# A change to a kernel

A Trainium2 kernel in raw Bass. Each change is traced through the code before it is run; then its result is given, and at the end why.

## The inputs

From the reference program:

~~~python
D_MODEL = 1024
BATCH = 1
SEQ = 1024
DEPTH = 2
HEAD_DIM = 64
ROPE_THETA = 10000.0
RMS_EPS = 1e-6
MIX_HALF = D_MODEL // 2
A_HEADS = MIX_HALF // HEAD_DIM
A_KV_HEADS = 2
IDX_HEADS = 8
IDX_DIM = 64
DSA_TOPK = 256
Q_BLOCK = 128
B_HEAD_DIM = 128
B_HEADS = MIX_HALF // B_HEAD_DIM
B_CHUNK = 64
C_WIDTH = MIX_HALF
C_BLOCKS = 8
C_BLOCK_W = C_WIDTH // C_BLOCKS
CONV_WIDTH = 4
RG_C = 8.0
D_HEADS = MIX_HALF // HEAD_DIM
D_KV_HEADS = 2
WINDOW = 128
MLP_HIDDEN = 4 * D_MODEL
N_EVEN = (DEPTH + 1) // 2
N_ODD = DEPTH // 2
EVEN_SPLITS = (A_HEADS * HEAD_DIM, A_KV_HEADS * HEAD_DIM, A_KV_HEADS * HEAD_DIM,
               IDX_HEADS * IDX_DIM, IDX_DIM, IDX_HEADS,
               MIX_HALF, MIX_HALF, MIX_HALF, MIX_HALF)
ODD_SPLITS = (C_WIDTH, C_WIDTH, D_HEADS * HEAD_DIM, D_KV_HEADS * HEAD_DIM, D_KV_HEADS * HEAD_DIM)
kernel_name = 'hybrid_dsa_hgrn2_rglru_swa_trunk'
~~~

The reference program's inputs, by name, type and shape:

~~~text
x: float32 [1, 1024, 1024]
positions: int32 [1, 1024]
norm_mix_g: float32 [2, 1024]
norm_mlp_g: float32 [2, 1024]
even_w_in: float32 [1, 1024, 3400]
even_w_out: float32 [1, 1024, 1024]
a_q_norm_g: float32 [1, 64]
a_k_norm_g: float32 [1, 64]
b_lb_logits: float32 [2, 512]
b_out_norm_g: float32 [1, 128]
odd_w_in: float32 [1, 1024, 1792]
odd_w_out: float32 [1, 1024, 1024]
c_conv_w: float32 [1, 4, 512]
c_conv_b: float32 [1, 512]
c_rgate_w: float32 [1, 8, 64, 64]
c_rgate_b: float32 [1, 512]
c_igate_w: float32 [1, 8, 64, 64]
c_igate_b: float32 [1, 512]
c_lambda: float32 [1, 512]
d_q_norm_g: float32 [1, 64]
d_k_norm_g: float32 [1, 64]
d_sinks: float32 [1, 8]
mlp_w_up: float32 [2, 1024, 4096]
mlp_w_down: float32 [2, 4096, 1024]
~~~

## The kernel

This version passes the check below. Parts that the changes do not touch are left out, as marked.

~~~python
from contextlib import ExitStack
import math
import numpy as np
import concourse.bass as bass
from concourse import mybir
ALU = mybir.AluOpType
ACT = mybir.ActivationFunctionType
AX_X = mybir.AxisListType.X
F32 = mybir.dt.float32
F32R = mybir.dt.float32r
BF16 = mybir.dt.bfloat16
F16 = mybir.dt.float16
I32 = mybir.dt.int32
I8 = mybir.dt.int8
P = 128
S = 1024
D = 1024
T = S // P
KC = D // P
HT = S // 2
HID = 4 * D
HD = 64
# ... lines 23 to 32 left out
R_GMIX, R_GMLP, R_CONVB, R_RB, R_IB, R_LAM, R_CONVW, R_LB, R_GB, R_AQ, R_AK, R_DQ, R_DK = (
# ... lines 34 to 37 left out
        self.engine, self.semaphore, self.value = engine, semaphore, 0
# ... lines 39 to 45 left out
    def link(self, instruction):
        self.wait(self.mark(instruction))
def build(nc, a, inv_freq, out, stop=None):
    with ExitStack() as ctx:
        base = (nc.sbuf_base + 31) // 32 * 32
        KB = 1024
        def at(name, off, shape, dt=F32):
            return nc.alloc_sbuf_tensor_at(name, shape, dt, offset=base + off)
        def sem(name):
            return ctx.enter_context(nc.semaphore(name))
        R_H, R_WH, R_WL, R_RAW, R_X, R_U, R_C = 0, 64 * KB, 96 * KB, 128 * KB, 136 * KB, 168 * KB, 200 * KB
        M1, M2 = R_WH + 16 * KB, R_WL + 16 * KB
# ... lines 58 to 70 left out
        xn = const("xn", 1024)
        ident, head_ones, rot = const("ident", 128), const("head_ones", 128), const("rot", 128)
        lmask = at("lmask", co[0], [P, 7, P], I8)
        cbias = const("cbias", 256)
# ... lines 75 to 77 left out
        epsc, onec = const("epsc", 1), const("onec", 1)
# ... lines 79 to 82 left out
        rq = const("rq", 64)
# ... lines 84 to 90 left out
        SCOFF = [0, 128]
        for q in range(2, T + 1):
            SCOFF.append(SCOFF[-1] + q * P)
        score = at("score", R_X, [P, SCOFF[T]])
        kT = at("kT", R_X + 18 * KB, [P, S])
        va = at("va", R_X + 22 * KB, [P, T, P])
        ikT = at("ikT", R_X + 26 * KB, [P, S])
        tmpB = at("tmpB", R_X + 26 * KB, [P, 2, HT])
        so = [R_X + 30 * KB]
# ... lines 100 to 107 left out
        iqT = at("iqT", R_U + 16 * KB, [P, 4, S])
        kf = at("kf", R_U + 16 * KB, [P, 4, S])
        cosT = at("cosT", M1, [P, S])
        sinT = at("sinT", M1 + 4 * KB, [P, S])
        rl = at("rl", M1 + 8 * KB, [P, 2, HT])
        bT = at("bT", M1, [P, 4, S])
        qf = at("qf", M2, [P, 4, S])
        vtmp = at("vtmp", M2 + 12 * KB, [P, HT])
        xg = at("xg", M2, [P, 2, HT])
        sq = at("sq", M2 + 4 * KB, [P, 2, HT])
# ... lines 118 to 125 stand in the diff
        PTHb = at("PTHb", M1, [P, 3, 512], F32R)
        PTLb = at("PTLb", M1 + 6 * KB, [P, 3, 512], F32R)
        qH0 = at("qH0", M1 + 12 * KB, [P, 2, 4, P], F32R)
        qL0 = at("qL0", R_U, [P, 4, S], F32R)
        kH0 = at("kH0", R_C, [P, S], F32R)
        kv0 = at("kv0", R_X + 18 * KB, [P, 3 * S + HD], F32R)
        kL0 = kv0[:, 0:S]
        vL0, vH0 = (kv0[:, i * S:(i + 1) * S].rearrange("p (t c) -> p t c", t=T) for i in (1, 2))
        vL0w, vH0w = (kv0[:, i * S - HD:(i + 1) * S + HD] for i in (1, 2))
        vB = at("vB", R_X, [P, T, 512])
        sbg = at("sbg", R_X + 16 * KB, [P, 4, S])
# ... lines 137 to 143 left out
        ek = at("ek", R_C, [P, 512])
        qe = at("qe", R_C + 2 * KB, [P, 512])
        oc = at("oc", R_U, [P, 4, S])
        dqT = at("dqT", R_U + 16 * KB, [P, 4, S])
        aa, th, ii, rc = (at(n, R_U + (16 + 4 * i) * KB, [P, S]) for i, n in enumerate(("aa", "th", "ii", "rc")))
        gel = at("gel", M1 + 8 * KB, [P, 2, S])
        dkT = at("dkT", M2 + 12 * KB, [P, S])
        dv = at("dv", M1 + 12 * KB, [P, T, P])
        xpad = at("xpad", M2, [P, S + 8])
        xc = at("xc", M2 + 4128, [P, S])
# ... lines 154 to 167 left out
        ps = ctx.enter_context(nc.psum_tensor("ps", [P, 8, 512], F32))
# ... lines 169 to 195 left out
        def slot_of(n):
            if n < U_OUT0:
                return n % 4
            if n < U_MIX1:
                return (n - U_OUT0) % 8
            if n < U_OUT1:
                return (n - U_MIX1) % 4
            return (n - U_OUT1) % 8
        def before_in_slot(n):
            for m in range(n - 1, -1, -1):
                if slot_of(m) == slot_of(n):
# ... lines 207 to 217 left out
        raw_landed = [sem("raw_landed0"), sem("raw_landed1")]
        w_hi_ready, w_ready = sem("w_hi_ready"), sem("w_ready")
        x_landed = [sem(f"x_landed{t}") for t in range(T)]
        own_act, own_dve, own_pool = sem("own_act"), sem("own_dve"), sem("own_pool")
        (const_landed, cs_saved, cs_landed, consts_built, tables_arg, tables_ready, ct_turned, ct_ready, small_arg,
         small_exp, n_sd, n_xn, n_turned, n_hi, n_lo, proj_done, proj_free, down_done, x_added, u_hi_ready, u_squared, u_ready,
         rot_done, rot_read, rope_done, sq_used, sdq_ready, sdk_ready, rq_ready, iw_turned, iw_ready, ik_copied,
         v_turned, v_ready, sc_done, sc_read, sc_added, topk_done, iw_rounded, blanks_ready, vb_saved, lf_ready, b_ready, hb_landed,
         masks_ready, gw_zero, gw_landed, conv_done, gate_done, gate_read, a_ready, frac_ready, root_ready, oc_ready,
         oc_hi, oc_lo, out_saved) = (sem(n) for n in (
             "const_landed cs_saved cs_landed consts_built tables_arg tables_ready ct_turned ct_ready small_arg "
             "small_exp n_sd n_xn n_turned n_hi n_lo proj_done proj_free down_done x_added u_hi_ready u_squared u_ready "
             "rot_done rot_read rope_done sq_used sdq_ready sdk_ready rq_ready iw_turned iw_ready ik_copied "
# ... lines 231 to 237 stand in the diff
            "p_turned", "pt_hi", "pt_lo", "pv_done", "o_hi", "o_lo")} for l in range(2)]
        hg = {n: sem("hg_" + n) for n in (
            "diff", "exp", "prod", "att", "att_read", "kl_arg", "kl_exp", "kl", "kl_turned", "klT", "qe_exp", "qe",
            "last_exp", "o", "o_sq", "o_ss", "o_sd", "o_norm", "o_turned", "o_full", "o_hi", "o_lo", "s_done",
            "s_ready", "q_moved", "b_moved")}
# ... lines 243 to 265 left out
        ROPE0 = [(k, j, hf) for k, j, _ in MIX0 if k in ("iq", "ik", "aq", "ak") for hf in range(2)]
        ROPE1 = [(k, j, hf) for k, j, _ in MIX1 if k in ("dq", "dk") for hf in range(2)]
        def rope_index(layer, kind, j, hf):
            return ROPE0.index((kind, j, hf)) if layer == 0 else len(ROPE0) + ROPE1.index((kind, j, hf))
        def sq_index(layer, kind, j, hf):
            order = [r for r in (ROPE0, ROPE1)[layer] if r[0] in ("aq", "ak", "dq", "dk")]
            return 10 * layer + order.index((kind, j, hf))
        def unit_used(n):
# ... lines 274 to 280 left out
            if n < U_OUT1:
                return proj_done, H_MIX1 + 2 * (n - U_MIX1) + 2
            if n < U_MLP1:
                return down_done, G_OUT1 + 16
# ... lines 285 to 290 stand in the diff
                   for g in range(0, len(kb), 2)] for l in range(2)]
        def groups_of(layer, m):
            return [i for i, g in enumerate(GROUPS[layer]) if g[0] == m]
        def groups_to(layer, m):
            return sum(g[0] < m for g in GROUPS[layer])
        def output_halves(layer, u):
            q, kv = divmod(u, 2)
            k0 = 4 * layer + 2 * kv
            for par in range(2):
                part = slice(par * HD, par * HD + HD)
                src = ps[part, 6 + kv, par * 2 * P:(par + 1) * 2 * P].rearrange("p (k c) -> p k c", k=2)
                yield part, (slice(k0, k0 + 2), slice(q * P, (q + 1) * P)), src
        @block.sync
        def _(sp):
            def load_unit(n, pieces):
                if n >= 2:
                    sp.wait_ge(w_ready, n - 1)
                dst = w_raw[:, n % 2, :].rearrange("p (k c) -> p k c", k=KC)
                for where, src in pieces:
                    d = dst[:, :, where] if where is not None else w_raw[:, n % 2, :]
# ... lines 311 to 322 left out
            for r, n in ((R_AQ, "a_q_norm_g"), (R_AK, "a_k_norm_g"), (R_DQ, "d_q_norm_g"), (R_DK, "d_k_norm_g")):
                sp.dma_start(crow[r:r + 1, :].rearrange("p (t c) -> p t c", t=2),
                             a[n].unsqueeze(1).to_broadcast((1, 2, HD))).then_inc(const_landed, 16)
# ... lines 326 to 328 left out
            for n, (_, _, pieces) in enumerate(MIX0):
                load_unit(n, pieces)
                if n == 3:
                    sp.wait_ge(tables_ready, 2)
                    sp.dma_start(scr_cs[:, 0, :], cosT[:]).then_inc(cs_saved, 16)
                    sp.dma_start(scr_cs[:, 1, :], sinT[:]).then_inc(cs_saved, 16)
# ... lines 335 to 337 left out
            def load_mlp(first, layer):
                up = a["mlp_w_up"][layer].rearrange("(k p) c -> p k c", p=P)
                with sp.Fori(0, MLP_ITERS) as i:
                    for j in range(8):
                        n = first + j
                        sp.wait_ge(w_ready, 8 * i + n - 1)
                        if j < 4:
                            dst = w_raw[:, n % 2, :].rearrange("p (k c) -> p k c", k=KC)
                            src = up[:, :, bass.ds((4 * i + j) * P, P)]
                        else:
                            dst = w_raw[:, n % 2, :]
                            src = a["mlp_w_down"][layer, bass.ds((4 * i + j - 4) * P, P), :]
                        sp.dma_start(dst, src).then_inc(raw_landed[n % 2], 16)
            load_out(U_OUT0, a["even_w_out"])
            load_mlp(U_MLP0, 0)
            for n, (_, _, pieces) in enumerate(MIX1):
                load_unit(U_MIX1 + n, pieces)
                if n == 1:
                    sp.wait_ge(gw_zero, 1)
                    for i, w in enumerate(("c_rgate_w", "c_igate_w")):
                        blocks = a[w][0].rearrange("(n two) c d -> two c n d", two=2)
                        for par in range(2):
                            rows_ = slice(par * HD, par * HD + HD)
                            sp.dma_start(gw[rows_, 4 * i:4 * i + 4, rows_], blocks[par]).then_inc(gw_landed, 16)
# ... lines 362 to 368 left out
        def _(pool):
# ... lines 370 to 387 left out
            def split_low(n):
                k = slot_of(n)
                pool.wait_ge(w_hi_ready, n + 1)
                g.tensor_tensor(w_lo[:, k, :], w_raw[:, n % 2, :], w_hi[:, k, :].bitcast(F32),
                                ALU.subtract).then_inc(w_ready, 1)
# ... lines 393 to 395 left out
            def split_mlp(first, group0):
                with pool.Fori(0, MLP_ITERS) as i:
                    for j in range(8):
# ... lines 399 to 406 left out
                        g.tensor_tensor(w_lo[:, j, :], w_raw[:, n % 2, :], w_hi[:, j, :].bitcast(F32),
                                        ALU.subtract).then_inc(w_ready, 1)
# ... lines 409 to 421 left out
            for l in range(7):
                B = 1 << l
# ... lines 424 to 431 left out
            for n in range(7 * T):
                c, l = divmod(n, 7)
                tk, B = slice(c * P, (c + 1) * P), 1 << l
# ... lines 435 to 442 left out
                if l == L_KL_PROD:
                    pool.wait_ge(hg["kl_exp"], c + 1)
                    g.tensor_tensor(heads(ek[:]), heads(ek[:]), kf[:, :, tk], ALU.mult).then_inc(hg["kl"], 1)
                if l == L_QE_PROD:
                    pool.wait_ge(hg["qe_exp"], c + 1)
                    g.tensor_tensor(heads(qe[:]), heads(qe[:]), qh[:, :, tk], ALU.mult).then_inc(hg["qe"], 1)
# ... lines 449 to 462 left out
            pool.wait_ge(sq_used, 20)
# ... lines 464 to 474 left out
        GAIN = [R_GMIX, R_GMLP, R_GMIX + 8, R_GMLP + 8]
        XN = [[xn, xn2], [xn, xn2], [xn], [xn, xn2]]
        @block.scalar
        def _(act):
            own = Count(act, own_act)
            s = nc.scalar
            def norm(phase):
                def high(t):
                    for b in range(2):
                        act.wait_ge(n_turned, phase * 16 + 2 * t + b + 1)
                        for k in range(4):
                            kc = 4 * b + k
                            ins = s.activation(h_hi[:, kc, t * P:(t + 1) * P],
                                               ps[:, (2 * t + b) % 4, k * P:(k + 1) * P], ACT.Identity,
                                               scale=cT[:, GAIN[phase] + kc:GAIN[phase] + kc + 1])
# ... lines 490 to 501 left out
            s.activation(cT[:], ps[:, 7, 0:N_ROWS], ACT.Copy).then_inc(ct_ready, 1)
# ... lines 503 to 505 left out
            s.activation(sinT[:], ang[:], ACT.Sin).then_inc(tables_ready, 1)
            s.activation(cosT[:], kk[:], ACT.Sin).then_inc(tables_ready, 1)
            norm(0)
            def rope_part(layer, kind, j, hf, p):
                r = rope_index(layer, kind, j, hf)
                act.wait_ge(proj_done, p + 1)
                if r >= 2:
                    act.wait_ge(rope_done, r - 1)
                src = ps[:, p % 4, :]
                gain = {"aq": R_AQ, "ak": R_AK, "dq": R_DQ, "dk": R_DK}.get(kind)
                if gain is None:
                    s.activation(xg[:, r % 2, :], src, ACT.Copy).then_inc(proj_free, 1)
                else:
                    q = sq_index(layer, kind, j, hf)
                    s.activation(xg[:, r % 2, :], src, ACT.Identity, scale=cT[:, gain:gain + 1])
                    if q >= 2:
                        act.wait_ge(sq_used, q - 1)
                    s.activation(sq[:, q % 2, :], src, ACT.Square).then_inc(proj_free, 1)
            def key_root(layer, hf):
# ... lines 525 to 534 stand in the diff
                act.wait_ge(v_turned, i + 1)
                s.activation(dst, ps[:, 5, :].rearrange("p (t c) -> p t c", t=4), ACT.Copy).then_inc(v_ready, 1)
            def attention(layer, Q, QH, K, KH, V, VH, L, PTH):
                A, R = att[layer], PTH.shape[1]
                def query_high(q):
                    if q >= 2:
                        act.wait_ge(A["qk_done"], 8 * (q - 1))
                    s.activation(QH[:, q % 2], Q[:, :, q * P:(q + 1) * P], ACT.Copy).then_inc(A["q_hi"], 1)
                def probabilities(n):
# ... lines 544 to 548 left out
                    bias = negm[:, n % 4:n % 4 + 1]
                    if layer == 1:
                        s.activation(es[:, n % 4:n % 4 + 1], sinkb[:, h:h + 1], ACT.Exp, bias=bias)
                    s.activation(L[:, n % 4, 0:w], L[:, n % 4, 0:w], ACT.Exp, bias=bias,
                                 accum_out=rows[:, n % 4:n % 4 + 1]).then_inc(A["p_ready"], 1)
                def turned_high(g):
# ... lines 555 to 559 left out
                    s.activation(PTH[:, g % R, 0:w], ps[:, 4 + g % 2, 0:w], ACT.Copy).then_inc(A["pt_hi"], 1)
                s.activation(KH[:], K[:], ACT.Copy).then_inc(A["k_hi"], 1)
                query_high(0)
                s.activation(VH, V[:], ACT.Copy).then_inc(A["v_hi"], 1)
                for m in range(N_PAIRS + 2):
# ... lines 565 to 575 left out
                    if m % 2 == 1 and m >= 3:
                        u = (m - 3) // 2
                        act.wait_ge(A["pv_done"], groups_to(layer, 2 * u + 2))
                        for part, dst, src in output_halves(layer, u):
                            ins = s.activation(h_hi[part, dst[0], dst[1]], src, ACT.Copy)
                        ins.then_inc(A["o_hi"], 1)
            def mlp(h0, g0, layer):
                with act.Fori(0, MLP_ITERS) as i:
                    for p in range(2 * MLP_GROUP):
                        j, hf = divmod(p, 2)
                        act.wait_ge(proj_done, 8 * i + (h0 + p + 1))
                        act.wait_ge(down_done, 16 * i + (g0 - 16 + 8 * (hf + 1)))
                        if p >= 2:
                            act.wait_ge(u_ready, 8 * i + (64 * layer + p - 1))
                        s.activation(ub[:, p % 2, :], ps[:, (h0 + p) % 4, :], ACT.Relu).then_inc(proj_free, 1)
                        act.wait_ge(proj_free, 8 * i + (h0 + p + 1))
# ... lines 592 to 608 stand in the diff
                                     ps[:, 6, :].rearrange("p (t c) -> p t c", t=4)[:, :, HD:HD + 8], ACT.Copy,
# ... lines 610 to 633 stand in the diff
            nb = 0
            for kind, j, _ in MIX0[11:]:
                for hf in range(2):
                    tk = slice(hf * HT, (hf + 1) * HT)
                    src = ps[:, p % 4, :]
# ... lines 639 to 649 left out
                    if kind == "bq":
                        s.activation(qf[:, j, tk], src, ACT.Silu).then_inc(proj_free, 1)
                    if kind == "bf":
                        s.activation(kf[:, j, tk], src, ACT.Sigmoid).then_inc(proj_free, 1)
                        act.wait_ge(proj_free, p + 1)
                        own.link(s.activation(bT[:, j, tk], kf[:, j, tk], ACT.Identity, scale=oml[:, j:j + 1],
                                              bias=lb[:, j:j + 1]))
                        own.link(s.activation(kf[:, j, tk], bT[:, j, tk], ACT.Identity, scale=-1.0, bias=onec[:]))
                    if kind == "bg":
# ... lines 659 to 664 left out
                        act.dma_start(scr_g[:, j, tk], tmpB[:, hf, :]).then_inc(sg_saved[hf], 16)
# ... lines 666 to 680 left out
            s.activation(kv0[:, 3 * S:], iw[:], ACT.Copy).then_inc(iw_rounded, 1)
# ... lines 682 to 685 left out
            for n in range(HG_SLOTS):
                c, l = divmod(n, 7)
                if c < T:
                    tk, B = slice(c * P, (c + 1) * P), 1 << l
                    e = cl[:, n % RING, :].rearrange("p (b j) -> p b j", j=2 * B)
                    act.wait_ge(hg["diff"], n + 1)
                    s.activation(e[:, :, 0:B], e[:, :, 0:B], ACT.Exp, scale=-1.0).then_inc(hg["exp"], 1)
                    s.activation(e[:, :, B:2 * B], e[:, :, B:2 * B], ACT.Exp).then_inc(hg["exp"], 1)
                    if l == L_KL_EXP:
                        act.wait_ge(hg["kl_arg"], c + 1)
                        s.activation(ek[:], ek[:], ACT.Exp, scale=-1.0).then_inc(hg["kl_exp"], 1)
                    if l == L_QE_EXP:
                        if c:
                            act.wait_ge(hg["o"], c)
                        s.activation(heads(qe[:]), bh[:, :, tk], ACT.Exp).then_inc(hg["qe_exp"], 1)
# ... lines 701 to 704 left out
                    if l == L_KL_COPY:
# ... lines 706 to 708 left out
                        s.activation(klT[:], ps[:, 4, :], ACT.Copy).then_inc(hg["klT"], 1)
# ... lines 710 to 721 left out
                if d is not None:
                    act.wait_ge(hg["o_full"], d + 1)
                    s.activation(h_hi[:, 4:8, d * P:(d + 1) * P], heads(vB[:, d, :]), ACT.Copy).then_inc(hg["o_hi"], 1)
# ... lines 725 to 732 left out
            act.dma_start(sinT[:], scr_cs[:, 1, :]).then_inc(cs_landed, 16)
            def gates(j):
# ... lines 735 to 737 left out
                s.activation(rr[:], ps[:, 4:6, :].rearrange("p b c -> p (b c)"), ACT.Sigmoid,
                             bias=cT[:, R_RB + j:R_RB + j + 1]).then_inc(gate_read, 1)
                s.activation(ii[:], ps[:, 6:8, :].rearrange("p b c -> p (b c)"), ACT.Sigmoid,
                             bias=cT[:, R_IB + j:R_IB + j + 1]).then_inc(gate_read, 1)
                act.wait_ge(gate_read, 2 * j + 1)
                s.activation(aa[:], rr[:], ACT.Exp, scale=sp_neg[:, j:j + 1]).then_inc(a_ready, 1)
                s.activation(th[:], rr[:], ACT.Tanh, scale=sp_pos[:, j:j + 1]).then_inc(a_ready, 1)
            def root(j):
                act.wait_ge(frac_ready, j + 1)
                s.activation(th[:], th[:], ACT.Sqrt, scale=2.0).then_inc(root_ready, 1)
            p = H_MIX1
            for kind, j, _ in MIX1:
                for hf in range(2):
                    tk = slice(hf * HT, (hf + 1) * HT)
                    src = ps[:, p % 4, :]
                    if kind == "cg":
# ... lines 754 to 756 left out
                        s.activation(gel[:, j % 2, tk], src, ACT.Gelu_apprx_tanh).then_inc(proj_free, 1)
                        if hf == 1 and j >= 1:
                            gates(j - 1)
                    elif kind == "cx":
# ... lines 761 to 763 left out
                        s.activation(xpad[:, 3 + hf * HT:3 + (hf + 1) * HT], src, ACT.Copy).then_inc(proj_free, 1)
# ... lines 765 to 768 left out
                        nv += 1
                    else:
                        if kind == "dq" and j == 0 and hf == 0:
                            gates(3)
                            root(3)
# ... lines 774 to 782 stand in the diff
            act.wait_ge(oc_lo, 4)
            act.wait_ge(rope_done, len(ROPE0) + len(ROPE1))
            attention(1, dqT, qH1, dkT, kH1, dv, vH1, Ld, PTHd)
            norm(3)
            mlp(H_MLP1, G_MLP1, 1)
        @block.vector
        def _(dve):
            own = Count(dve, own_dve)
            v = nc.vector
            def norm_tile(phase, t):
# ... lines 793 to 795 left out
                own.link(v.reciprocal(rstd[:, t:t + 1], sd[:, t:t + 1]))
# ... lines 797 to 799 left out
            def norm_low(phase, t):
                for b in range(2):
                    dve.wait_ge(n_hi, 16 * phase + 2 * t + b + 1)
                    for k in range(4):
                        kc = 4 * b + k
                        dst = slice(t * P, (t + 1) * P)
                        ins = v.scalar_tensor_tensor(
                            out=h_lo[:, kc, dst], in0=ps[:, (2 * t + b) % 4, k * P:(k + 1) * P],
                            scalar=cT[:, GAIN[phase] + kc:GAIN[phase] + kc + 1],
                            in1=h_hi[:, kc, dst].bitcast(F32), op0=ALU.mult, op1=ALU.subtract)
                    ins.then_inc(n_lo, 1)
            def add_bank(g, i, t, hf, first_x=None):
# ... lines 812 to 814 left out
                dst = x[:, t, hf * HT:(hf + 1) * HT]
                v.tensor_tensor(dst, ps[:, 4 + g % 4, :], dst, ALU.add).then_inc(x_added, 1)
# ... lines 817 to 848 left out
            link(v.reciprocal(sm[:, 4:8], sm[:, 4:8]))
# ... lines 850 to 852 left out
            link(v.reciprocal(sm[:, 12:16], sm[:, 12:16]))
# ... lines 854 to 868 left out
            def rotate(layer, kind, j, hf):
                r = rope_index(layer, kind, j, hf)
                tk = slice(hf * HT, (hf + 1) * HT)
                b = r % 2
# ... lines 873 to 887 stand in the diff
            def query_scale(layer):
                dve.wait_ge(sdq_ready, layer + 1)
                link(v.reciprocal(rq[:], rq[:]))
# ... lines 891 to 914 stand in the diff
                if h == 0:
                    v.tensor_scalar(dst, rl[:, n % 2, 0:w], iw[:, 8 * q:8 * q + 1], None, ALU.mult) \
                        .then_inc(sc_added, 1)
                else:
                    dve.wait_ge(sc_added, n)
                    v.scalar_tensor_tensor(out=dst, in0=rl[:, n % 2, 0:w], scalar=iw[:, 8 * q + h:8 * q + h + 1],
                                           in1=dst, op0=ALU.mult, op1=ALU.add).then_inc(sc_added, 1)
                if h == NH - 1 and (q * P) // 512 == bk:
# ... lines 923 to 928 stand in the diff
            marks = [0, 0]
            def count(n, q, level, op, dst):
                w = (q + 1) * P
                own.wait(marks[n % 2])
                marks[n % 2] = own.mark(v.tensor_scalar(cdump[:, n % 2, 0:w], block_of(q), level, 0.0, op, ALU.add,
                                                        accum_out=dst))
# ... lines 935 to 951 left out
            for bit in range(30, -1, -1):
                for gi, (g0, g1) in enumerate(groups):
# ... lines 954 to 985 left out
            def log_decay(i):
                h, c = i // T, i % T
                part = bh[:, h, c * P:(c + 1) * P]
# ... lines 989 to 992 left out
            def attention(layer, Q, QH, QL, K, KH, KL, V, VH, VL, L, PTH, PTL, bias_of):
                A, R = att[layer], PTH.shape[1]
                nbank = [0]
                def query_low(q):
                    part = slice(q * P, (q + 1) * P)
# ... lines 998 to 1025 left out
                def scale(n):
# ... lines 1027 to 1037 left out
                def turned_low(g):
# ... lines 1039 to 1043 left out
                    v.tensor_tensor(PTL[:, g % R, 0:w], ps[:, 4 + g % 2, 0:w], PTH[:, g % R, 0:w].bitcast(F32),
                                    ALU.subtract).then_inc(A["pt_lo"], 1)
                dve.wait_ge(A["k_hi"], 1)
                v.tensor_tensor(KL, K[:], KH[:].bitcast(F32), ALU.subtract).then_inc(A["k_lo"], 1)
                query_low(0)
                dve.wait_ge(A["v_hi"], 1)
                v.tensor_tensor(VL, V[:], VH.bitcast(F32), ALU.subtract).then_inc(A["v_lo"], 1)
# ... lines 1051 to 1077 left out
            for n in range(HG_SLOTS):
                c, l = divmod(n, 7)
                if c < T:
                    tk, B = slice(c * P, (c + 1) * P), 1 << l
# ... lines 1082 to 1086 left out
                    v.tensor_tensor(cl[:, n % RING, :].rearrange("p (h b j) -> p h b j", h=4, j=2 * B), bb, ref,
                                    ALU.subtract).then_inc(hg["diff"], 1)
                    if l == L_KL_ARG:
# ... lines 1090 to 1092 left out
                        v.tensor_tensor(heads(ek[:]), bh[:, :, tk], last, ALU.subtract).then_inc(hg["kl_arg"], 1)
# ... lines 1094 to 1148 left out
            def mlp_body(i8, i16, h0, g0, layer, last=None):
                for p in range(2 * MLP_GROUP):
# ... lines 1151 to 1155 left out
                    dst = slice(hf * HT, (hf + 1) * HT)
# ... lines 1157 to 1207 left out
            for j in range(4):
                dve.wait_ge(oc_hi, j + 1)
                v.tensor_tensor(h_lo[:, j, :], oc[:, j, :], h_hi[:, j, :].bitcast(F32), ALU.subtract) \
                    .then_inc(oc_lo, 1)
            dve.wait_ge(rope_done, len(ROPE0) + len(ROPE1))
            dve.wait_ge(consts_built, 2)
            dve.wait_ge(oc_lo, 4)
            for c in (0, HD + 2 * S):
                v.tensor_copy(kv1[:, c:c + HD], onec[:].to_broadcast((P, HD))).then_inc(blanks_ready, 1)
            attention(1, dqT, qH1, qL1, dkT, kH1, kL1[:], dv, vH1, vL1, Ld, PTHd, PTLd, lambda q: cbias[:, (P if q == 0 else 0):2 * P])
# ... lines 1218 to 1222 left out
        def _(pe):
            t_ = nc.tensor
            def turn(phase, t):
# ... lines 1226 to 1228 left out
                for b in range(2):
                    if t >= 2:
                        pe.wait_ge(n_lo, 16 * phase + 2 * (t - 2) + b + 1)
                    for k in range(4):
                        ins = t_.transpose(ps[:, (2 * t + b) % 4, k * P:(k + 1) * P],
                                           buf[:, (4 * b + k) * P:(4 * b + k + 1) * P], ident[:])
                    ins.then_inc(n_turned, 1)
            def products(out_, lhs, rhs, first, last):
                (ah, al), (bh, bl) = lhs, rhs
# ... lines 1238 to 1255 stand in the diff
                        pe.wait_ge(x_added, i16 + (g + hf - 3))
                    ts_, cs = slice(t * P, (t + 1) * P), slice(hf * HT, (hf + 1) * HT)
                    for k, slot in enumerate(slots):
                        if w_last is not None and k == len(slots) - 1:
                            pe.wait_ge(w_ready, w_last)
                        ins = products(ps[:, 4 + (g + hf) % 4, :], (src[0][:, k, ts_], src[1][:, k, ts_]),
                                       (w_hi[:, slot, cs], w_lo[:, slot, cs]), k == 0, k == len(slots) - 1)
                    ins.then_inc(down_done, 1)
            def out_projection(phase, n0, g0):
                pe.wait_ge(w_ready, n0 + 7)
                for t in range(T + 2):
                    if t < T:
                        down((h_hi, h_lo), list(range(8)), g0 + 2 * t, 0, t, n0 + 8 if t == 0 else None)
                    if t >= 2:
                        turn(phase, t - 2)
            def up_group(i8, h0, n0, layer):
                for p in range(2 * MLP_GROUP):
                    j, hf = divmod(p, 2)
# ... lines 1274 to 1280 stand in the diff
            def down_group(i8, i16, g0, n0, layer, turns=None):
                down_wait(i8, n0, layer)
                for t in range(T):
                    if t == T // 2:
                        pe.wait_ge(u_ready, i8 + (64 * layer + 8))
                    down((u_hi, u_lo), [4, 5, 6, 7], g0 + 2 * t, i16, t)
                    if turns is not None and t >= 2:
                        turn(turns, t - 2)
# ... lines 1289 to 1297 stand in the diff
                        if layer == 0:
                            pe.wait_ge(iw_ready, 2)
                        else:
# ... lines 1301 to 1314 stand in the diff
                    for t in range(4):
                        ins = t_.transpose(ps[:, 6, t * P:(t + 1) * P], xg[:, r % 2, t * P:(t + 1) * P], ident[:])
                    ins.then_inc(iw_turned, 1)
# ... lines 1318 to 1323 stand in the diff
                    ins = t_.transpose(ps[:, 5, t * P:(t + 1) * P], buf[:, t * P:(t + 1) * P], ident[:])
                ins.then_inc(v_turned, 1)
            def attention(layer, QH, QL, KH, KL, VH, VL, L, PTH, PTL):
                A, R = att[layer], PTH.shape[1]
# ... lines 1328 to 1330 left out
                def logits(n):
# ... lines 1332 to 1334 left out
                    part = slice(h // 4 * HD, h // 4 * HD + HD)
# ... lines 1336 to 1339 left out
                    for bk in range((w + 511) // 512):
                        wb = min(512, w - bk * 512)
                        ks = slice(kb[0] * P + bk * 512, kb[0] * P + bk * 512 + wb)
                        ins = products(ps[:, 2 * (n % 2) + bk, 0:wb],
                                       (QH[part, q % 2, h % 4, :], QL[part, h % 4, q * P:(q + 1) * P]),
                                       (KH[part, ks], KL[part, ks]), True, True)
# ... lines 1346 to 1393 left out
            t_.transpose(ps[:, 7, 0:N_ROWS], crow[:], ident[0:N_ROWS, 0:N_ROWS]).then_inc(ct_turned, 1)
# ... lines 1395 to 1398 left out
            pending = None
            def follow(layer, kind, j, hf, p):
                nonlocal nv
                if kind in ("iq", "ik", "aq", "ak", "dq", "dk"):
                    rope_products(layer, kind, j, hf, p)
                elif kind in ("av", "dv"):
                    turn_values(nv, p, (vtmp, vtmp1)[layer], len(ROPE0) + layer * len(ROPE1))
                    nv += 1
                elif kind == "bi":
                    turn_values(nv, p, tmpB[:, 0, :], len(ROPE0))
                    nv += 1
# ... lines 1410 to 1437 stand in the diff
            pe.wait_ge(sc_read, len(SC_ITEMS))
            pe.wait_ge(rope_done, len(ROPE0))
            attention(0, qH0, qL0, kH0, kL0, vH0w, vL0w, Lb, PTHb, PTLb)
            pe.wait_ge(att[0]["o_lo"], 2 * T)
            pe.wait_ge(hg["q_moved"], 16)
            for n in range(HG_SLOTS):
                c, l = divmod(n, 7)
                if c < T:
                    tk = slice(c * P, (c + 1) * P)
                    for i in ([8 * c] if l == 0 else []) + [8 * c + l + 1]:
# ... lines 1448 to 1451 left out
                        for h in range(4):
                            hs = slice(h * P, (h + 1) * P)
                            keys, queries = (cl[:, n % RING, hs],) * 2 if i % 8 else (kf[:, h, tk], qh[:, h, tk])
                            ins = t_.matmul(ps[:, i % 4, hs], keys, queries, start=True, stop=True)
                        ins.then_inc(hg["att"], 1)
                    if l == L_KL_TURN:
# ... lines 1458 to 1460 left out
                        for h in range(4):
                            hs = slice(h * P, (h + 1) * P)
                            ins = t_.transpose(ps[:, 4, hs], ek[:, hs], ident[:])
# ... lines 1464 to 1504 left out
            pending = None
# ... lines 1506 to 1518 left out
            for n, (kind, j, _) in enumerate(MIX1):
                for hf in range(2):
# ... lines 1521 to 1523 left out
                    pending = (kind, j, hf, p)
# ... lines 1525 to 1533 left out
            pe.wait_ge(sdq_ready, 2)
            pe.wait_ge(sdk_ready, 4)
            pe.wait_ge(rope_done, len(ROPE0) + len(ROPE1))
# ... lines 1537 to 1564 left out
~~~

## The check

Each version is built for the chip and then run in the instruction-level simulator with its race detector on. The run must end, and the outputs must be finite and agree with the reference within bounds. A version can fail by a data race, a semaphore race, a deadlock, NaN or inf, wrong values, a read of memory that it has not written, or a refusal by the build. The simulator fills memory that was never written with NaN and refuses most reads of bytes that still belong to an earlier tile.

## Change 1, to the kernel above

~~~diff
--- before.py
+++ after.py
@@ -118,8 +118,9 @@
         t2 = at("t2", M2 + 8 * KB, [P, 2, HT])
         cdump = at("cdump", R_C, [P, 2, 1024], BF16)
         pref = at("pref", R_C + 2 * KB, [P, 1024], F16)
-        iqH = at("iqH", M1 + 12 * KB, [P, 2, 4, P], F32R)
-        ikH = at("ikH", M2 + 8 * KB, [P, S], F32R)
+        iqS = [at("iqS0", M1 + 12 * KB, [P, 8, P], F32R), at("iqS1", R_X + 22 * KB, [P, 8, P], F32R)]
+        ikH = at("ikH", R_C, [P, S], F32R)
+        key_rms = [at("root0", M2 + 14 * KB, [P, HT]), at("root1", R_C, [P, HT])]
         iqL = at("iqL", R_U + 16 * KB, [P, 4, S], F32R)
         ikL = at("ikL", R_X + 26 * KB, [P, S], F32R)
         Lb = at("Lb", M2, [P, 4, 1024])
@@ -231,7 +232,7 @@
              "v_turned v_ready sc_done sc_read sc_added topk_done iw_rounded blanks_ready vb_saved lf_ready b_ready hb_landed "
              "masks_ready gw_zero gw_landed conv_done gate_done gate_read a_ready frac_ready root_ready oc_ready "
              "oc_hi oc_lo out_saved").split())
-        ik_hi, ik_lo, iq_hi, iq_lo = sem("ik_hi"), sem("ik_lo"), sem("iq_hi"), sem("iq_lo")
+        ik_hi, ik_lo, iq_hi, iq_lo, iq_moved = (sem(n) for n in ("ik_hi", "ik_lo", "iq_hi", "iq_lo", "iq_moved"))
         sg_saved = [sem("sg_saved0"), sem("sg_saved1")]
         att = [{n: sem(f"{n}{l}") for n in (
             "k_hi", "v_hi", "k_lo", "v_lo", "q_hi", "q_lo", "qk_done", "masked", "negm_ready", "p_ready", "p_scaled",
@@ -285,6 +286,11 @@
             i, j = divmod(n - U_MLP1, 8)
             return (proj_done, H_MLP1 + 8 * i + 2 * j + 2) if j < 4 else (down_done, G_MLP1 + 16 * i + 16)
         SC_ITEMS = [(q, bk, h) for q in range(2, T) for bk in range((q * P + P + 511) // 512) for h in range(NH)]
+        SC_FIRST, SC_HALVES = 12, 8
+        SC_PER = -(-len(SC_ITEMS) // SC_HALVES)
+        def sc_items(p):
+            i = (p - SC_FIRST) * SC_PER
+            return range(i, min(i + SC_PER, len(SC_ITEMS))) if 0 <= p - SC_FIRST < SC_HALVES else range(0)
         def key_blocks(layer, q):
             return list(range(q + 1)) if layer == 0 else list(range(max(q - 1, 0), q + 1))
         GROUPS = [[(m, kb[g:g + 2], g) for m in range(N_PAIRS) for kb in [key_blocks(l, m // 4)]
@@ -525,10 +531,10 @@
                 act.wait_ge(sq_used, 10 * layer + 9 + hf)
                 if hf:
                     act.wait_ge(rope_done, rope_index(layer, "ak" if layer == 0 else "dk", 0, 0) + 1)
-                s.activation(xn[:, 0:HT], ps[:, 7, :], ACT.Sqrt, scale=1.0 / HD, bias=epsc[:]).then_inc(sdk_ready, 1)
+                s.activation(key_rms[layer][:], ps[:, 5, :], ACT.Sqrt, scale=1.0 / HD, bias=epsc[:]).then_inc(sdk_ready, 1)
             def query_root(layer):
                 act.wait_ge(sq_used, 10 * layer + 8)
-                s.activation(rq[:], ps[:, 6, 0:64], ACT.Sqrt, scale=1.0 / HD, bias=epsc[:]).then_inc(sdq_ready, 1)
+                s.activation(rq[:], ps[:, 5, 0:64], ACT.Sqrt, scale=1.0 / HD, bias=epsc[:]).then_inc(sdq_ready, 1)
             def values_part(i, dst, p, buf):
                 act.wait_ge(proj_done, p + 1)
                 s.activation(buf, ps[:, p % 4, :], ACT.Copy).then_inc(proj_free, 1)
@@ -592,17 +598,52 @@
                         s.activation(u_hi[:, j, hf * HT:(hf + 1) * HT], ub[:, p % 2, :], ACT.Square) \
                             .then_inc(u_hi_ready, 1)
             p, nv = 0, 0
+            def index_query_high(q):
+                if q >= 4:
+                    act.wait_ge(sc_done, max(n for n, i in enumerate(SC_ITEMS) if i[0] == q - 2) + 1)
+                for par in range(2):
+                    part = slice(par * HD, par * HD + HD)
+                    s.activation(iqS[q % 2][part, par:8:2, :], iqT[part, :, q * P:(q + 1) * P], ACT.Copy) \
+                        .then_inc(iq_hi, 1)
+            def index_query_move(q):
+                act.wait_ge(iq_lo, q - 1)
+                for par in range(2):
+                    part, other = slice(par * HD, par * HD + HD), slice((1 - par) * HD, (1 - par) * HD + HD)
+                    act.dma_start(iqS[q % 2][other, par:8:2, :].bitcast(F32),
+                                  iqL[part, :, q * P:(q + 1) * P].bitcast(F32)) \
+                        .then_inc(iq_moved, 16)
             for kind, j, _ in MIX0[:11]:
                 for hf in range(2):
+                    if p == SC_FIRST:
+                        act.wait_ge(rope_done, rope_index(0, "ik", 0, 1) + 1)
+                        act.dma_start(ikT[HD:P, :], ikT[0:HD, :]).then_inc(ik_copied, 16)
+                        index_query_high(2)
+                        index_query_high(3)
+                        act.wait_ge(ik_copied, 16)
+                        s.activation(ikH[:], ikT[:], ACT.Copy).then_inc(ik_hi, 1)
+                        index_query_move(2)
+                        index_query_move(3)
+                    for n in sc_items(p):
+                        q, bk, h = SC_ITEMS[n]
+                        w = min(512, (q + 1) * P - bk * 512)
+                        act.wait_ge(sc_done, n + 1)
+                        if n >= 2:
+                            act.wait_ge(sc_added, n - 1)
+                        s.activation(rl[:, n % 2, 0:w], ps[:, 6 + n % 2, 0:w], ACT.Relu).then_inc(sc_read, 1)
+                        if bk == 0 and h == 2 and 4 <= q + 1 < T:
+                            index_query_high(q + 1)
+                        if bk == 0 and h == 6 and 4 <= q + 1 < T:
+                            index_query_move(q + 1)
                     if kind == "av":
+                        act.wait_ge(sc_done, len(SC_ITEMS))
                         values_part(nv, va[:, 4 * hf:4 * hf + 4, :], p, vtmp[:])
                         nv += 1
                     else:
                         rope_part(0, kind, j, hf, p)
                     if kind == "ak":
+                        if hf == 0:
+                            query_root(0)
                         key_root(0, hf)
-                        if hf == 1:
-                            query_root(0)
                     if kind == "ik":
                         act.wait_ge(iw_turned, hf + 1)
                         s.activation(iw[:, 32 * hf:32 * hf + 32].rearrange("p (t c) -> p t c", t=4),
@@ -610,24 +651,6 @@
                                      scale=float(np.float32(HD ** -0.5) * np.float32(8 ** -0.5))) \
                             .then_inc(iw_ready, 1)
                     p += 1
-            act.wait_ge(rope_done, rope_index(0, "ik", 0, 1) + 1)
-            act.dma_start(ikT[HD:P, :], ikT[0:HD, :]).then_inc(ik_copied, 16)
-            def index_query_high(q):
-                if q >= 4:
-                    act.wait_ge(sc_done, max(n for n, i in enumerate(SC_ITEMS) if i[0] == q - 2) + 1)
-                s.activation(iqH[:, q % 2], iqT[:, :, q * P:(q + 1) * P], ACT.Copy).then_inc(iq_hi, 1)
-            act.wait_ge(rope_done, len(ROPE0))
-            act.wait_ge(ik_copied, 16)
-            s.activation(ikH[:], ikT[:], ACT.Copy).then_inc(ik_hi, 1)
-            index_query_high(2)
-            for n, (q, bk, h) in enumerate(SC_ITEMS):
-                w = min(512, (q + 1) * P - bk * 512)
-                if bk == 0 and h == 2 and q + 1 < T:
-                    index_query_high(q + 1)
-                act.wait_ge(sc_done, n + 1)
-                if n >= 2:
-                    act.wait_ge(sc_added, n - 1)
-                s.activation(rl[:, n % 2, 0:w], ps[:, 6 + n % 2, 0:w], ACT.Relu).then_inc(sc_read, 1)
             act.wait_ge(sc_added, len(SC_ITEMS))
             act.wait_ge(rope_done, len(ROPE0))
             act.wait_ge(cs_saved, 32)
@@ -774,9 +797,9 @@
                             act.wait_ge(oc_ready, 4)
                         rope_part(1, kind, j, hf, p)
                         if kind == "dk":
+                            if hf == 0:
+                                query_root(1)
                             key_root(1, hf)
-                            if hf == 1:
-                                query_root(1)
                     p += 1
             for j in range(4):
                 s.activation(h_hi[:, j, :], oc[:, j, :], ACT.Copy).then_inc(oc_hi, 1)
@@ -873,15 +896,15 @@
                 dve.wait_ge(rot_done, r + 1)
                 if kind == "ik":
                     dve.wait_ge(iw_turned, hf + 1)
-                v.tensor_tensor(t2[:, b, :], ps[:, 4 + b, :], sinT[:, tk], ALU.mult).then_inc(rot_read, 1)
+                v.tensor_tensor(t2[:, b, :], ps[:, 4, :], sinT[:, tk], ALU.mult).then_inc(rot_read, 1)
                 link(v.tensor_tensor(xg[:, b, :], xg[:, b, :], cosT[:, tk], ALU.mult))
                 dve.wait_ge(rot_read, r + 1)
                 if kind in ("ak", "dk"):
                     link(v.tensor_tensor(t2[:, b, :], xg[:, b, :], t2[:, b, :], ALU.add))
                     dve.wait_ge(sdk_ready, 2 * layer + hf + 1)
-                    link(v.reciprocal(xn[:, HT:2 * HT], xn[:, 0:HT]))
+                    link(v.reciprocal(key_rms[layer][:], key_rms[layer][:]))
                     dst = (kT if layer == 0 else dkT)[:, tk]
-                    v.tensor_tensor(dst, t2[:, b, :], xn[:, HT:2 * HT], ALU.mult).then_inc(rope_done, 1)
+                    v.tensor_tensor(dst, t2[:, b, :], key_rms[layer][:], ALU.mult).then_inc(rope_done, 1)
                 else:
                     dst = {"iq": iqT, "aq": qT, "dq": dqT}[kind][:, j, tk] if kind != "ik" else ikT[:, tk]
                     v.tensor_tensor(dst, xg[:, b, :], t2[:, b, :], ALU.add).then_inc(rope_done, 1)
@@ -891,24 +914,16 @@
                 link(v.tensor_scalar(rq[:], rq[:], float(HD ** -0.5), None, ALU.mult))
             dve.wait_ge(tables_ready, 2)
             dve.wait_ge(proj_done, 1)
-            for kind, j, hf in ROPE0:
-                rotate(0, kind, j, hf)
-            query_scale(0)
-            link(v.tensor_copy(score[:, 0:P], cbias[:, P:2 * P]))
-            link(v.memset(score[:, P:2 * P], 0.0))
-            link(v.tensor_copy(score[:, 2 * P:3 * P], cbias[:, P:2 * P]))
-            dve.wait_ge(iw_ready, 2)
             def index_query_low(q):
                 part = slice(q * P, (q + 1) * P)
-                dve.wait_ge(iq_hi, q - 1)
-                v.tensor_tensor(iqL[:, :, part], iqT[:, :, part], iqH[:, q % 2].bitcast(F32), ALU.subtract) \
-                    .then_inc(iq_lo, 1)
-            dve.wait_ge(ik_hi, 1)
-            v.tensor_tensor(ikL[:], ikT[:], ikH[:].bitcast(F32), ALU.subtract).then_inc(ik_lo, 1)
-            index_query_low(2)
-            for n, (q, bk, h) in enumerate(SC_ITEMS):
-                if bk == 0 and h == 2 and q + 1 < T:
-                    index_query_low(q + 1)
+                dve.wait_ge(iq_hi, 2 * (q - 1))
+                for par in range(2):
+                    half = slice(par * HD, par * HD + HD)
+                    ins = v.tensor_tensor(iqL[half, :, part], iqT[half, :, part],
+                                          iqS[q % 2][half, par:8:2, :].bitcast(F32), ALU.subtract)
+                ins.then_inc(iq_lo, 1)
+            def add_scores(n):
+                q, bk, h = SC_ITEMS[n]
                 w = min(512, (q + 1) * P - bk * 512)
                 dst = score[:, SCOFF[q] + bk * 512:SCOFF[q] + bk * 512 + w]
                 dve.wait_ge(sc_read, n + 1)
@@ -923,6 +938,22 @@
                     dve.wait_ge(sc_added, n + 1)
                     diag = score[:, SCOFF[q] + q * P:SCOFF[q] + (q + 1) * P]
                     link(v.tensor_tensor(diag, diag, cbias[:, P:2 * P], ALU.add))
+                if bk == 0 and h == 2 and 4 <= q + 1 < T:
+                    index_query_low(q + 1)
+            for p, (kind, j, hf) in enumerate(ROPE0):
+                if p + 1 == SC_FIRST:
+                    link(v.tensor_copy(score[:, 0:P], cbias[:, P:2 * P]))
+                    link(v.memset(score[:, P:2 * P], 0.0))
+                    link(v.tensor_copy(score[:, 2 * P:3 * P], cbias[:, P:2 * P]))
+                    dve.wait_ge(iw_ready, 2)
+                    index_query_low(2)
+                    index_query_low(3)
+                    dve.wait_ge(ik_hi, 1)
+                    v.tensor_tensor(ikL[:], ikT[:], ikH[:].bitcast(F32), ALU.subtract).then_inc(ik_lo, 1)
+                for n in sc_items(p + 1):
+                    add_scores(n)
+                rotate(0, kind, j, hf)
+            query_scale(0)
             def block_of(q):
                 return score[:, SCOFF[q]:SCOFF[q] + (q + 1) * P]
             NB = T - 2
@@ -1238,18 +1269,20 @@
                 t_.matmul(out_, ah, bh, start=first, stop=False)
                 t_.matmul(out_, ah, bl, start=False, stop=False)
                 return t_.matmul(out_, al, bh, start=False, stop=last)
-            def project(p, n_wait, slot, hf, in_loop=None):
+            def project(p, slot, hf, between=None):
                 for k in range(KC):
+                    if between is not None:
+                        between(k)
                     ws, hs = slice(k * P, (k + 1) * P), slice(hf * HT, (hf + 1) * HT)
                     ins = products(ps[:, p % 4, :], (w_hi[:, slot, ws], w_lo[:, slot, ws]),
                                    (h_hi[:, k, hs], h_lo[:, k, hs]), k == 0, k == KC - 1)
                 ins.then_inc(proj_done, 1)
-            def project_unit_half(p, n, hf):
+            def project_unit_half(p, n, hf, between=None):
                 if hf == 0:
                     pe.wait_ge(w_ready, n + 1)
                 if p >= 4:
                     pe.wait_ge(proj_free, p - 3)
-                project(p, None, slot_of(n), hf)
+                project(p, slot_of(n), hf, between)
             def down(src, slots, g, i16, t, w_last=None):
                 for hf in range(2):
                     if g + hf >= 4:
@@ -1274,7 +1307,7 @@
                     if hf == 0:
                         pe.wait_ge(w_ready, i8 + (n0 + j + 1))
                     pe.wait_ge(proj_free, i8 + (h0 + p - 3))
-                    project(h0 + p, None, j, hf)
+                    project(h0 + p, j, hf)
             def down_wait(i8, n0, layer):
                 pe.wait_ge(w_ready, i8 + (n0 + 8))
                 pe.wait_ge(u_ready, i8 + (64 * layer + 7))
@@ -1289,9 +1322,9 @@
             def rope_products(layer, kind, j, hf, p):
                 r = rope_index(layer, kind, j, hf)
                 pe.wait_ge(proj_free, p + 1)
-                if r >= 2:
-                    pe.wait_ge(rot_read, r - 1)
-                t_.matmul(ps[:, 4 + r % 2, :], rot[:], xg[:, r % 2, :], start=True, stop=True).then_inc(rot_done, 1)
+                if r >= 1:
+                    pe.wait_ge(rot_read, r)
+                t_.matmul(ps[:, 4, :], rot[:], xg[:, r % 2, :], start=True, stop=True).then_inc(rot_done, 1)
                 if kind in ("aq", "dq"):
                     q = sq_index(layer, kind, j, hf)
                     if j == 0 and hf == 0:
@@ -1301,14 +1334,16 @@
                             pe.wait_ge(gate_read, 8)
                     for t in range(4):
                         c = 8 * (4 * hf + t) + 2 * j
-                        ins = t_.matmul(ps[:, 6, c:c + 2], sq[:, q % 2, t * P:(t + 1) * P],
+                        ins = t_.matmul(ps[:, 5, c:c + 2], sq[:, q % 2, t * P:(t + 1) * P],
                                         head_ones[:, 0:P:HD], start=True, stop=True)
                     ins.then_inc(sq_used, 1)
                 if kind in ("ak", "dk"):
                     q = sq_index(layer, kind, j, hf)
                     if hf:
                         pe.wait_ge(sdk_ready, 2 * layer + 1)
-                    t_.matmul(ps[:, 7, :], head_ones[:], sq[:, q % 2, :], start=True, stop=True).then_inc(sq_used, 1)
+                    else:
+                        pe.wait_ge(sdq_ready, layer + 1)
+                    t_.matmul(ps[:, 5, :], head_ones[:], sq[:, q % 2, :], start=True, stop=True).then_inc(sq_used, 1)
                 if kind == "ik":
                     if hf:
                         pe.wait_ge(iw_ready, 1)
@@ -1318,6 +1353,7 @@
             def turn_values(i, p, buf, n_rope):
                 pe.wait_ge(proj_free, p + 1)
                 pe.wait_ge(rot_read, n_rope)
+                pe.wait_ge(sdk_ready, 2 if n_rope == len(ROPE0) else 4)
                 if i:
                     pe.wait_ge(v_ready, i)
                 for t in range(4):
@@ -1410,28 +1446,26 @@
             p = 0
             for n, (kind, j, _) in enumerate(MIX0):
                 for hf in range(2):
-                    project_unit_half(p, n, hf)
+                    items = list(sc_items(p))
+                    def scores(k):
+                        for m in items[k * SC_PER // KC:(k + 1) * SC_PER // KC]:
+                            q, bk, h = SC_ITEMS[m]
+                            w = min(512, (q + 1) * P - bk * 512)
+                            ks = slice(bk * 512, bk * 512 + w)
+                            if m == 0:
+                                pe.wait_ge(ik_lo, 1)
+                            if bk == 0 and h == 0:
+                                pe.wait_ge(iq_moved, 32 * (q - 1))
+                            if m >= 2:
+                                pe.wait_ge(sc_read, m - 1)
+                            t_.matmul(ps[:, 6 + m % 2, 0:w], iqS[q % 2][:, h, :], ikH[:, ks], start=True, stop=False)
+                            t_.matmul(ps[:, 6 + m % 2, 0:w], iqS[q % 2][:, h, :], ikL[:, ks], start=False, stop=True) \
+                                .then_inc(sc_done, 1)
+                    project_unit_half(p, n, hf, scores if items else None)
                     if pending is not None:
                         follow(0, *pending)
                     pending = (kind, j, hf, p)
                     p += 1
-                if n == 10:
-                    follow(0, *pending)
-                    pending = None
-                    pe.wait_ge(ik_lo, 1)
-                    pe.wait_ge(sdq_ready, 1)
-                    pe.wait_ge(sdk_ready, 2)
-                    for m, (q, bk, h) in enumerate(SC_ITEMS):
-                        w = min(512, (q + 1) * P - bk * 512)
-                        part = slice(h % 2 * HD, h % 2 * HD + HD)
-                        if m >= 2:
-                            pe.wait_ge(sc_read, m - 1)
-                        if bk == 0 and h == 0:
-                            pe.wait_ge(iq_lo, q - 1)
-                        ks = slice(bk * 512, bk * 512 + w)
-                        products(ps[:, 6 + m % 2, 0:w],
-                                 (iqH[part, q % 2, h // 2, :], iqL[part, h // 2, q * P:(q + 1) * P]),
-                                 (ikH[part, ks], ikL[part, ks]), True, True).then_inc(sc_done, 1)
             follow(0, *pending)
             pe.wait_ge(proj_free, H_MLP0)
             pe.wait_ge(v_ready, nv)
~~~

### Trace

1. Hunks in order.
- Buffers: `iqH` becomes `iqS` (two [P,8,P] slots, at M1+12 KB and R_X+22 KB); `ikH` moves to R_C; `key_rms` appears at M2+14 KB and R_C.
- Semaphores: `iq_moved` is added.
- Tables: `SC_FIRST, SC_HALVES = 12, 8`, `SC_PER` and `sc_items`.
- Scalar: `key_root` and `query_root` read bank 5. Index scores move into the MIX0 half loop, with DMA moves of the low parts. `query_root` comes before `key_root`, at `hf == 0`, in both layers.
- Vector: rotation reads bank 4 only and the root reciprocal runs in place. Score additions interleave with `rotate`.
- Tensor: `project` takes `between`. Rope products use bank 4 and squares bank 5. `turn_values` gains a wait on `sdk_ready`. Scores run inside `project`, as two K=128 matmuls.

2. Sizes. `SC_ITEMS` has one bank for q=2 and q=3 and two for q=4 to 7: 10 banks by 8 heads = 80 items. `SC_PER` is 10, so p=12 takes items 0 to 9, p=13 takes 10 to 19, p=18 takes 60 to 69 and p=19 takes 70 to 79.

3. Which unit is p=18? The MIX0 definition is left out, so the order is derived from the waits.
- `MIX0[:11]` holds iq (4), ik, aq (4), ak and av.
- `key_root` waits `sq_used, 10 * layer + 9 + hf`. In the passing version that count needs all eight aq halves first, so ak follows aq.
- At p=12 the scalar engine waits for the rope of ik's second half, and the scores need every iq head, so these are expected in halves 0 to 9.
- av waits `sc_done` 80 before its own half, so it must come after p=19.
- That leaves ak at p=18 and 19 and av at 20 and 21.

4. Memory of the new buffers. `score` ends at SCOFF[8] = 4608 words, which is 18 KB; `kT` takes 18 to 22 KB, and `iqS1` takes 22 to 26 KB, the bytes of `va`. Could a value copy overwrite live queries? av waits `sc_done, len(SC_ITEMS)` before writing `va`, so no. `root0` at M2+14 KB lies past `vtmp` (12 to 14 KB) and `t2` (8 to 12 KB). Layer 1's `dkT` fills M2+12 to 16 KB, and there the root goes to R_C instead. Other users of R_C in left-out lines cannot be judged.

5. Start of the scores. At p=12 the scalar engine waits `rope_done` 10. The vector engine at its own p=11 reaches `index_query_low(2)`, needing `iq_hi` 2, then low(3), needing 4. Each `index_query_high` adds 2, and the values match. `ik_hi` follows, then `ik_lo` 1 on the vector engine and the moves on the scalar engine: 32 per q. The tensor engine waits `iq_moved` 32 for q=2 and 64 for q=3. Does in-place `ikL` over `ikT` lose data early? The subtraction waits `ik_hi`, after the scalar copy has read `ikT`. This start proceeds.

6. Arithmetic of the score. For even h, partitions 0 to 63 of `iqS[:, h]` hold the high part and the other half receives the low part by DMA; odd h is mirrored. `ikH` and `ikL` hold both halves through the `ikT` copy. The two matmuls therefore sum high and low against `ikH`, then against `ikL`. All 128 rows are written before `iq_moved` passes.

7. Middle trip, p=13, items 10 to 19. At item 10 (q=3, h=2) the scalar engine runs `index_query_high(4)`, waiting `sc_done` 8, already met. The vector engine runs low(4) after adding item 10. At item 14 the move waits `iq_lo` 3. The tensor engine starts q=4 at item 16, waiting `iq_moved` 96. Item 15 waits only `sc_read` 14, so nothing circles here.

8. Bank 5. Query squares fill columns 0 to 63, then the key squares fill the whole bank. Could the key matmul land before the query root is read? `pe.wait_ge(sdq_ready, layer + 1)` closes it. The second key half waits `sdk_ready`, and the values wait 2. Bank 4 is guarded by `rot_read, r`.

9. The end of the score run: is each engine's order of scores against key roots compatible? The tensor loop is `project_unit_half(p, n, hf, scores if items else None)`, then `follow(0, *pending)`, where pending is the previous half. Iteration p=18 issues scores 60 to 69 inside the projection, then the products of p=17 (the last aq half), raising `sq_used` to 8. Iteration p=19 issues scores 70 to 79 inside the projection, and only afterwards follows p=18, whose key matmul raises `sq_used` to 9.

10. The scalar engine at p=18 reads items 60 to 69, giving `sc_read` 70, then runs `rope_part` for p=18. `query_root(0)` waits `sq_used` 8, which arrives from step 9. Next `key_root(0, 0)` waits `sq_used` 9. Items 70 to 79 are read only in the p=19 iteration, after this wait.

11. The tensor engine at p=19: item 70 waits `sc_read` 69 and item 71 waits 70, both met. Item 72 executes `pe.wait_ge(sc_read, m - 1)` with value 71. With slices `k * 10 // 8`, item 72 falls at k=2, well before the projection ends. `sc_read` 71 requires the scalar engine to read item 70, but it is held at `sq_used` 9. `sq_used` 9 requires the key matmul behind this projection.

12. Can anything else break the circle? `sc_read` is raised in the printed code only by the scalar `Relu`, and `sq_used` for this key half only by the tensor engine's `rope_products`. The vector engine at this point runs `add_scores(70)`, waiting `sc_read` 71 as well, so it joins the stall. The Trainium skill's page on TensorE says its queue can pull LDWEIGHTS ahead while MATMULs keep program order, so the later key matmul cannot pass the blocked score matmul. Each engine has its own instruction stream, so its later semaphore work is not reached either.

13. Was the removed arrangement free of this? There the scores began after `follow` of the last unit and after `sdq_ready` and `sdk_ready`, so no key root was pending. Layer 1 has no score items, so moving its roots makes no such circle.

14. Weighing. The riskiest new memory uses in printed lines close by waits. The stall at item 72 happens on every schedule, since it follows from program order on two engines. It depends on ak occupying p=18, which the printed waits force. The forecast is a hang, with the tensor engine at `sc_read` 71, the scalar engine at `sq_used` 9 and the vector engine at `sc_read` 71.

Verdict before the run: it deadlocks (chance of passing: 5 in 100).

### Result

The version failed with a semaphore race.

~~~text
SemaphoreRace: PE (I-9642) waits for semaphore $176 iq_moved >= 32, which can be met by Activation (I-1473) (incremented it to 16), Activation (I-1474) (incremented it to 32) and also by Activation (I-1476) (incremented it to 48), Activation (I-1477) (incremented it to 64): on hardware the wait may pass after either.
~~~

## Trying a fix

PE waits `iq_moved` >= 32 for q=2. Activation issues `index_query_move(2)` (I-1473, I-1474, counts 16 and 32) and, after a wait on `iq_lo` only, `index_query_move(3)` (I-1476, I-1477, counts 48 and 64). All four transfers may be in flight; q=3's increments are ordered neither after q=2's nor after PE's wait, so 32 need not mean q=2 landed. The added pair of moves sharing one count set it off. Each slot needs its own semaphore; draining q=2 first would serialize the moves. Per slot, PE expects 32 * (q // 2), and the next move follows `sc_done` of the slot's previous query. Separately, steps 9 to 12 leave a circle: `key_root(0, 0)` must follow the reads of items 70 to 79.

~~~diff
--- before.py
+++ after.py
@@ -233,5 +233,6 @@
              "masks_ready gw_zero gw_landed conv_done gate_done gate_read a_ready frac_ready root_ready oc_ready "
              "oc_hi oc_lo out_saved").split())
-        ik_hi, ik_lo, iq_hi, iq_lo, iq_moved = (sem(n) for n in ("ik_hi", "ik_lo", "iq_hi", "iq_lo", "iq_moved"))
+        ik_hi, ik_lo, iq_hi, iq_lo = (sem(n) for n in ("ik_hi", "ik_lo", "iq_hi", "iq_lo"))
+        iq_moved = [sem("iq_moved0"), sem("iq_moved1")]
         sg_saved = [sem("sg_saved0"), sem("sg_saved1")]
         att = [{n: sem(f"{n}{l}") for n in (
@@ -612,5 +613,5 @@
                     act.dma_start(iqS[q % 2][other, par:8:2, :].bitcast(F32),
                                   iqL[part, :, q * P:(q + 1) * P].bitcast(F32)) \
-                        .then_inc(iq_moved, 16)
+                        .then_inc(iq_moved[q % 2], 16)
             for kind, j, _ in MIX0[:11]:
                 for hf in range(2):
@@ -644,5 +645,7 @@
                         if hf == 0:
                             query_root(0)
-                        key_root(0, hf)
+                        else:
+                            key_root(0, 0)
+                            key_root(0, 1)
                     if kind == "ik":
                         act.wait_ge(iw_turned, hf + 1)
@@ -1456,5 +1459,5 @@
                                 pe.wait_ge(ik_lo, 1)
                             if bk == 0 and h == 0:
-                                pe.wait_ge(iq_moved, 32 * (q - 1))
+                                pe.wait_ge(iq_moved[q % 2], 32 * (q // 2))
                             if m >= 2:
                                 pe.wait_ge(sc_read, m - 1)
~~~

Queries 2, 4, 6 and 3, 5, 7 now count 32, 64, 96 on separate semaphores, and a slot's next transfers start only after PE has passed its earlier wait. Scalar reads items 70 to 79 before waiting for `sq_used` 9, so the p=19 projection can finish and the key products follow. One more semaphore is used. The remaining risk is a reuse of R_C or M2 in left-out lines that the first race hid; the printed orderings make passing likely. Chance of passing: 83 in 100.

The patched version passed the check.

The pass confirms the patch as a whole: the race report is gone and the run ends. It cures the race with one semaphore per slot and keeps both moves in flight. The try's "Each slot needs its own semaphore" is stricter than the rule: on the one semaphore, a wait for 64 before q=2 would also count all four transfers that can be in flight there. The `key_root(0, 0)` hunk was not run alone, so the stall of steps 9 to 12 is traced, not shown by a run. That hunk gives up the first key root's place in p=18. The patched version was not run on a chip.

## Why change 1 failed

The deciding rule is in the message and in the Trainium skill's DMA page: DMAs in flight that share a semaphore can satisfy a wait before the earlier one's data has landed, since each engine posts its own +1; the page asks for one semaphore per in-flight slot. By the page a chip could be harmed too: the matmul could read `iqS[0]` before its low half arrived.

Within a parity the new counts hold, because q=4's move follows `iq_lo` 3, hence `iq_hi` 6, hence `sc_done` for all of q=2, which follows the tensor wait.

Before the change no DMA moved the queries: the tensor engine read `iqH` and `iqL` directly and waited on `iq_lo`, raised by the vector engine alone.

For the stall, the rule is that an engine must not wait for work that stands, on another engine, behind a wait for its own later work. Formerly the scores came after the last `follow` of that stretch and after the root waits.

The trace in hindsight. Step 5 gives the counts of the code rightly, but its "This start proceeds" is false, since the run failed there: the step checked totals only and assumed that 32 means q=2's two DMAs. Step 6, "All 128 rows are written before `iq_moved` passes", rests on the same assumption and is false for q=2. Step 7's 96 is sound: q=5's move is issued only after item 22 is scored, which follows that wait, so 96 needs all six earlier DMAs; 64 for q=3 is sound in the same way.

Steps 9 to 12 hold by the printed order as a second fault, which no run reached. The patched version lacks it, because `key_root(0, 0)` moves to the `hf == 1` branch, after items 70 to 79 are read. The simulator met the race first, at the start of the scores. Step 14 therefore forecast a p=19 stall where an earlier fault ended the run, and its "The riskiest new memory uses in printed lines close by waits" is false for the low half of `iqS[0]`.

To carry over. When a change adds DMAs that count on one semaphore, list which of them can be in flight at each wait; a threshold below the total of those in flight does not identify the earlier transfers, unless the later ones are issued only after the earlier ones have landed.
